# A change to a kernel

A Trainium2 kernel in Tile for eight cores. Each change is traced through the code before it is run; then its result is given, and at the end why.

## The inputs

From the reference program:

~~~python
D_MODEL = 1024
BATCH = 1
SEQ = 512
DEPTH = 1
DEC_BATCH = 1
DEC_SEQ = 512
PAST_LEN = 128
GRID_W = 64
POOL_WINDOWS = (2, 4, 8, 16)
POOL_GROUP = 128
POOL_WIDTH = POOL_GROUP * len(POOL_WINDOWS)
N_HEADS = 8
N_KV_HEADS = 2
HEAD_DIM = 64
Q_WIDTH = N_HEADS * HEAD_DIM
KV_WIDTH = N_KV_HEADS * HEAD_DIM
ROPE_THETA = 10000.0
Q_BLOCK = 128
IN_WIDTH = POOL_WIDTH + Q_WIDTH + 2 * KV_WIDTH + 2 * D_MODEL
N_KEYS = 128
N_EXPERTS = N_KEYS * N_KEYS
PEER_HEADS = 8
PEER_QDIM = 256
PEER_HALF = PEER_QDIM // 2
PEER_TOPK = 16
TOKEN_CHUNK = 128
EPS = 1e-6
kernel_name = "hybrid_pool_gqa_peer_encoder"
_drawn_inputs = setup_float32
def setup_float32(seed: int = 0) -> dict:
    key = jax.random.key(0)
    ks = jax.random.split(key, 17)
    f32 = jnp.float32
    nrm = lambda k, shape: jax.random.normal(k, shape, f32)
    return {
        "x_prompt": nrm(ks[0], (BATCH, SEQ, D_MODEL)),
        "x_sample": nrm(ks[1], (DEC_BATCH, DEC_SEQ, D_MODEL)),
        "g_mix": 1.0 + 0.05 * nrm(ks[2], (DEPTH, D_MODEL)),
        "w_in": nrm(ks[3], (DEPTH, D_MODEL, IN_WIDTH)) * D_MODEL ** -0.5,
        "pool_w": nrm(ks[4], (DEPTH, len(POOL_WINDOWS), POOL_GROUP, POOL_GROUP)) * POOL_GROUP ** -0.5,
        "pool_scale": 1.0 + 0.1 * nrm(ks[5], (DEPTH, POOL_WIDTH)),
        "q_norm": 1.0 + 0.05 * nrm(ks[6], (DEPTH, HEAD_DIM)),
        "k_norm": 1.0 + 0.05 * nrm(ks[7], (DEPTH, HEAD_DIM)),
        "w_pool_out": nrm(ks[8], (DEPTH, POOL_WIDTH, D_MODEL)) * POOL_WIDTH ** -0.5,
        "w_attn_out": nrm(ks[9], (DEPTH, Q_WIDTH, D_MODEL)) * Q_WIDTH ** -0.5,
        "w_out": nrm(ks[10], (DEPTH, D_MODEL, D_MODEL)) * D_MODEL ** -0.5,
        "g_ffn": 1.0 + 0.05 * nrm(ks[11], (DEPTH, D_MODEL)),
        "w_query": nrm(ks[12], (DEPTH, D_MODEL, PEER_HEADS * PEER_QDIM)) * D_MODEL ** -0.5,
        "sub_keys": nrm(ks[13], (DEPTH, PEER_HEADS, 2, N_KEYS, PEER_HALF)) * PEER_HALF ** -0.5,
        "expert_u": nrm(ks[14], (DEPTH, N_EXPERTS, D_MODEL)) * D_MODEL ** -0.5,
        "expert_v": nrm(ks[15], (DEPTH, N_EXPERTS, D_MODEL)) * 0.25,
        "g_final": 1.0 + 0.05 * nrm(ks[16], (D_MODEL,)),
    }
def setup_float32(seed=0):
    import zlib
    import numpy as np
    out = dict(_drawn_inputs(seed))
    spreads = {}
    factors = {'q_norm': 8.0, 'k_norm': 8.0}
    for name, (base, spread) in spreads.items():
        noise = np.random.default_rng([zlib.crc32(name.encode()), seed]).standard_normal(out[name].shape)
        drawn = base * np.exp(spread * noise) if base else spread * noise
        out[name] = __import__('jax').numpy.asarray(drawn.astype(out[name].dtype))
    for name, factor in factors.items():
        out[name] = (out[name] * factor).astype(out[name].dtype)
    return out
def setup_inputs():
    return {k: jnp.asarray(v).astype(jnp.bfloat16) for k, v in setup_float32(0).items()}
~~~

## The kernel

This version passes the check below.

~~~python
import numpy as np
import concourse.bass as bass
from concourse import mybir
from concourse.masks import make_identity
F32 = mybir.dt.float32
BF = mybir.dt.bfloat16
I32 = mybir.dt.int32
A = mybir.AluOpType
ACT = mybir.ActivationFunctionType
AX = mybir.AxisListType
RG = [list(range(8))]
EPS = 1e-6
NEG = -3.0e38
NU = 10
def input_shard_spec():
    c8 = ("core_a", "core_b", "hbm")
    return {"expert_u": (None, c8, None), "expert_v": (None, c8, None)}
def kernel(tc, ins, outs):
    import ml_dtypes
    nc = tc.nc
    pid = nc.sync.partition_id()
    gid = nc.gpsimd.partition_id()
    tid = nc.tensor.partition_id()
    rows = np.repeat(np.arange(8), 64)
    cols = np.tile(np.arange(64), 8)
    inv = 10000.0 ** (-np.arange(16, dtype=np.float64) / 16)
    ar, ac = rows[:, None] * inv, cols[:, None] * inv
    cos = np.concatenate([np.cos(ar), np.cos(ar), np.cos(ac), np.cos(ac)], 1)
    sin = np.concatenate([-np.sin(ar), np.sin(ar), -np.sin(ac), np.sin(ac)], 1)
    rope_np = np.stack([cos, sin], 1).reshape(4, 128, 2, 64).transpose(1, 2, 0, 3).astype(np.float32).copy()
    band = np.zeros((4, 512, 512), np.float64)
    tt = np.arange(512)
    for g, w in enumerate((2, 4, 8, 16)):
        lo = np.clip(tt - w // 2, 0, 512)
        hi = np.clip(tt + w - w // 2, 0, 512)
        for o in range(512):
            band[g, lo[o]:hi[o], o] += 1.0 / (hi[o] - lo[o])
            band[g, o, o] -= 1.0
    band_np = band.reshape(4, 4, 128, 512).transpose(0, 2, 1, 3).reshape(4, 128, 2048).astype(ml_dtypes.bfloat16)
    sel_np = np.zeros((8, 2), np.float32)
    sel_np[np.arange(8), np.arange(8) % 2] = 1.0
    rope_d = nc.inline_tensor(rope_np, name="ropetab")
    band_d = nc.inline_tensor(band_np, name="bandtab")
    sel_d = nc.inline_tensor(sel_np, name="seltab")
    blk_d = nc.inline_tensor(np.kron(np.eye(16), np.ones((4, 4))).astype(np.float32), name="blktab")
    x_in = [ins["x_prompt"], ins["x_sample"]]
    w_in = ins["w_in"][0].rearrange("(k p) c -> p k c", p=128)
    V, S, G, PE, SY = nc.vector, nc.scalar, nc.gpsimd, nc.tensor, nc.sync
    from contextlib import ExitStack
    with ExitStack() as es:
        main = es.enter_context(tc.sbuf_pool(name="main", bufs=1))
        psum = es.enter_context(tc.psum_pool(name="psum", bufs=1))
        def ps(shape, dt=F32, tag="mm", bufs=3):
            return psum.tile(shape, dt, tag=tag, bufs=bufs, name="ps_" + tag)
        def tp(shape, dt=BF):
            return psum.tile(shape, dt, tag="tp", bufs=2, name="ps_tp")
        def slot(tag, shape, name):
            return main.tile(shape, BF, tag=tag, bufs=1, name=name)
        ident = main.tile([128, 128], BF, name="ident")
        make_identity(nc, ident[:])
        iota_k = main.tile([128, 128], I32, name="iota_k")
        G.iota(iota_k[:], [[1, 128]], base=0, channel_multiplier=0)
        mhalf = main.tile([128, 16], F32, name="mhalf")
        G.memset(mhalf[:], -0.5)
        ET = mybir.EngineType
        p1 = tc.sbuf_pool(name="p1", bufs=1)
        P1 = p1.__enter__()
        xo = main.tile([128, 1024], BF, name="xo")
        gs_nat = P1.tile([16, 128], BF, name="gs_nat")
        rope_t = P1.tile([128, 2, 4, 64], F32, name="rope_t")
        gqk = P1.tile([128, 2, 64], BF, name="gqk")
        wraw = P1.tile([128, 8, 320], BF, tag="g5", name="wraw")
        sel = P1.tile([128, 2], F32, name="sel")
        grp = pid // 4
        pg = pid // 2
        xall = slot("sC0", [128, 8, 1024], "xall")
        xn = [xall[:, u, :] for u in range(8)]
        def load_x(u):
            SY.dma_start(out=xn[u], in_=x_in[u // 4][0, (u % 4) * 128:(u % 4 + 1) * 128, :])
        SY.dma_start(out=gs_nat[0:8, :], in_=ins["g_mix"][0].rearrange("(k p) -> k p", p=128))
        SY.dma_start(out=gs_nat[8:16, :], in_=ins["g_ffn"][0].rearrange("(k p) -> k p", p=128))
        load_x(0)
        SY.dma_start(out=wraw[:, :, 0:64], in_=w_in[:, :, bass.ds(pid * 64 + 512, 64)])
        SY.dma_start(out=wraw[:, :, 64:128], in_=w_in[:, :, bass.ds(grp * 64 + 1024, 64)])
        for u in range(1, 5):
            load_x(u)
        SY.dma_start(out=gqk[:, 0, :], in_=ins["q_norm"][0].partition_broadcast(128))
        SY.dma_start(out=gqk[:, 1, :], in_=ins["k_norm"][0].partition_broadcast(128))
        SY.dma_start(out=rope_t[:], in_=rope_d[:])
        load_x(5)
        load_x(6)
        load_x(7)
        SY.dma_start(out=wraw[:, :, 128:192], in_=w_in[:, :, bass.ds(grp * 64 + 1152, 64)])
        SY.dma_start(out=wraw[:, :, 192:320], in_=w_in[:, :, bass.ds(pg * 128, 128)])
        SY.dma_start(out=sel[:], in_=sel_d[bass.ds(pid, 1), :].squeeze(0).partition_broadcast(128))
        SY.dma_start(out=xo[0:64, :], in_=x_in[0][0, bass.ds(pid * 64, 64), :])
        SY.dma_start(out=xo[64:128, :], in_=x_in[1][0, bass.ds(pid * 64, 64), :])
        bandt = P1.tile([128, 4, 512], BF, tag="k4", name="bandt")
        pw = P1.tile([128, 128], BF, name="pw")
        pscb = P1.tile([128, 1], BF, name="pscb")
        wg = []
        for n in range(4):
            t = slot("u%d" % n, [128, 8, 512], "wg")
            SY.dma_start(out=t[:], in_=w_in[:, :, 1280 + n * 512:1280 + (n + 1) * 512])
            wg.append(t)
            if n == 0:
                SY.dma_start(out=bandt[:], in_=band_d[bass.ds(pg, 1)].squeeze(0).rearrange("p (t n) -> p t n", t=4))
                SY.dma_start(out=pw[:], in_=ins["pool_w"][0, bass.ds(pg, 1)].squeeze(0))
                SY.dma_start(out=pscb[:], in_=ins["pool_scale"][0, bass.ds(pg * 128, 128)].unsqueeze(1))
        un = {}
        def load_u(i):
            if i < 6:
                un[i] = unx[:, i, :]
            else:
                t = main.tile([128, 1024], BF, tag="un", bufs=4, name="un")
                un[i] = t[:]
            return SY.dma_start(out=un[i], in_=ins["expert_u"][0, i * 128:(i + 1) * 128, :])
        wap = slot("sA", [128, 8, 1024], "wap")
        SY.dma_start(out=wap[:, 0:4], in_=ins["w_attn_out"][0].rearrange("(g d) n -> d g n", d=128))
        SY.dma_start(out=wap[:, 4:8], in_=ins["w_pool_out"][0].rearrange("(g d) n -> d g n", d=128))
        wout = slot("sB", [128, 8, 1024], "wout")
        wq = []
        wq_v = ins["w_query"][0].rearrange("(k p) c -> p k c", p=128)
        mansched = tc.manual_schedule(engines={ET.PE, ET.DVE, ET.Activation, ET.SP, ET.Pool})
        mansched.__enter__()
        def warm(n):
            while n > 0:
                pt = ps([128, 8, 128], BF, tag="m1")
                for k in range(min(n, 8)):
                    PE.transpose(pt[:, k, :], ident[:], ident[:])
                n -= 8
        warm(16)
        xT = main.tile([128, 8, 1024], BF, tag="x16", name="xT")
        rx = P1.tile([128, 4, 8], F32, name="rx")
        vv = P1.tile([128, 8, 2, 64], BF, tag="sqv", name="vv")
        psel = P1.tile([128, 4, 128], BF, name="psel")
        fl = lambda ap: ap.rearrange("p t c -> p (t c)")
        def x_transpose(u):
            pt = tp([128, 8, 128])
            for k in range(8):
                PE.transpose(pt[:, k, :], xall[:, u, k * 128:(k + 1) * 128], ident[:])
            return pt
        def x_evac(u, pt, eng):
            (V.tensor_copy if eng is V else S.copy)(xT[:, :, u * 128:(u + 1) * 128], pt[:])
        def x_square(u):
            sq = P1.tile([128, 1024], BF, tag="sq", bufs=1, name="sq")
            S.activation(out=sq[:], in_=xn[u], func=ACT.Square, scale=1.0 / 32, accum_out=rx[:, 0, u:u + 1])
        def x_rms():
            G.tensor_tensor(out=rx[:, 2, :], in0=rx[:, 1, :], in1=mhalf[:, 0:8], op=A.pow)
        gcol = main.tile([128, 16], F32, name="gcol")
        whi = P1.tile([128, 8, 320], BF, name="whi")
        wlo = P1.tile([128, 8, 128], BF, tag="wl", name="wlo")
        wf = P1.tile([128, 8, 128], F32, tag="PT2", bufs=2, name="wf")
        tabs = P1.tile([128, 2, 4, 2, 64], F32, name="tabs")
        gf = P1.tile([128, 2, 64], F32, name="gf")
        def zqk(s):
            zq = ps([128, 4, 128], tag="m1")
            yield zq
            for t in range(4):
                u = s * 4 + t
                for k in range(8):
                    PE.matmul(zq[:, t, :], lhsT=xT[:, k, u * 128:(u + 1) * 128], rhs=whi[:, k, 0:128], start=(k == 0), stop=False)
                for k in range(8):
                    PE.matmul(zq[:, t, :], lhsT=xT[:, k, u * 128:(u + 1) * 128], rhs=wlo[:, k, :], start=False, stop=(k == 7))
                yield
        def gated_weights():
            V.tensor_tensor(out=wf[:], in0=wraw[:, :, 0:128], in1=gb(128), op=A.mult)
            V.tensor_copy(whi[:, :, 0:128], wf[:])
            V.tensor_tensor(out=wlo[:], in0=wf[:], in1=whi[:, :, 0:128], op=A.subtract)
        gb = lambda n: gcol[:, 0:8].unsqueeze(2).to_broadcast([128, 8, n])
        pts = {}
        gpt = ps([128, 16], BF, tag="m1")
        PE.transpose(gpt[:], gs_nat[:], ident[0:16, 0:16])
        V.tensor_copy(gcol[:], gpt[:])
        pts[0] = x_transpose(0)
        warm(16)
        x_square(0)
        x_evac(0, pts[0], V)
        gated_weights()
        pts[1] = x_transpose(1)
        warm(3)
        x_evac(1, pts[1], S)
        x_square(1)
        pts[2] = x_transpose(2)
        warm(4)
        x_evac(2, pts[2], V)
        pts[3] = x_transpose(3)
        x_evac(3, pts[3], S)
        S.activation(out=gf[:, 0, :], in_=gqk[:, 0, :], func=ACT.Copy, scale=0.125)
        S.copy(gf[:, 1, :], gqk[:, 1, :])
        x_square(2)
        for cq in range(2):
            G.tensor_tensor(out=tabs[:, 0, :, cq, :], in0=rope_t[:, 0], in1=gf[:, cq, :].unsqueeze(1).to_broadcast([128, 4, 64]), op=A.mult)
            for ab in range(2):
                o = tabs[:, 1, :, cq, :].rearrange("p t (h b d) -> p t h b d", h=2, b=2)[:, :, :, ab, :]
                i0 = rope_t[:, 1].rearrange("p t (h b d) -> p t h b d", h=2, b=2)[:, :, :, ab, :]
                i1 = gf[:, cq, :].rearrange("p (h b d) -> p h b d", h=2, b=2)[:, :, 1 - ab, :].unsqueeze(1).to_broadcast([128, 4, 2, 16])
                G.tensor_tensor(out=o, in0=i0, in1=i1, op=A.mult)
        G.tensor_tensor(out=whi[:, :, 128:320], in0=wraw[:, :, 128:320], in1=gb(192), op=A.mult)
        z0g = zqk(0)
        zq0 = next(z0g)
        next(z0g)
        pts[4] = x_transpose(4)
        x_evac(4, pts[4], V)
        next(z0g)
        pts[5] = x_transpose(5)
        x_evac(5, pts[5], V)
        x_square(3)
        next(z0g)
        pts[6] = x_transpose(6)
        x_evac(6, pts[6], V)
        next(z0g)
        x_square(4)
        V.tensor_scalar(out=rx[:, 1, 0:4], in0=rx[:, 0, 0:4], scalar1=EPS, scalar2=None, op0=A.add)
        pts[7] = x_transpose(7)
        x_evac(7, pts[7], V)
        cats, qkTs = [], []
        def rope_a(s, zq):
            t1 = P1.tile([128, 4, 128], F32, tag="t1", bufs=1, name="t1")
            t2 = P1.tile([128, 4, 128], F32, tag="t2", bufs=1, name="t2")
            t3 = P1.tile([128, 4, 128], F32, tag="xr", bufs=2, name="t3")
            nr = P1.tile([128, 3, 4, 2], F32, tag="nr", bufs=2, name="nr")
            S.activation(out=t3[:], in_=zq[:], func=ACT.Square, scale=0.125)
            V.tensor_tensor(out=t1[:], in0=zq[:], in1=tabs[:, 0].rearrange("p t c d -> p t (c d)"), op=A.mult)
            yield
            V.tensor_reduce(out=nr[:, 0].rearrange("p t c -> p (t c)"), in_=t3[:].rearrange("p t (c d) -> p (t c) d", c=2), axis=AX.X, op=A.add)
            V.scalar_tensor_tensor(out=nr[:, 1], in0=rx[:, 1, s * 4:s * 4 + 4].unsqueeze(2).to_broadcast([128, 4, 2]), scalar=EPS,
                                   in1=nr[:, 0], op0=A.mult, op1=A.add)
            G.tensor_tensor(out=nr[:, 2], in0=nr[:, 1], in1=mhalf[:, 0:8].rearrange("p (t c) -> p t c", c=2), op=A.pow)
            yield
            v5 = lambda ap: ap.rearrange("p t (c b d) -> p (t c) b d", c=4, b=2)
            for ab in range(2):
                V.tensor_tensor(out=v5(t2[:])[:, :, ab, :], in0=v5(zq[:])[:, :, 1 - ab, :],
                                in1=v5(tabs[:, 1].rearrange("p t c d -> p t (c d)"))[:, :, ab, :], op=A.mult)
            V.tensor_tensor(out=t1[:], in0=t1[:], in1=t2[:], op=A.add)
            yield t1, nr
        def rope_n(t1, nr):
            xr = P1.tile([128, 4, 128], F32, tag="xr", bufs=2, name="xr")
            V.tensor_tensor(out=xr[:].rearrange("p t (c d) -> p t c d", c=2), in0=t1[:].rearrange("p t (c d) -> p t c d", c=2),
                            in1=nr[:, 2].unsqueeze(3).to_broadcast([128, 4, 2, 64]), op=A.mult)
            yield
            cat = P1.tile([128, 3, 4, 2, 64], BF, tag="cat", bufs=2, name="cat")
            kx = xr[:, :, 64:128].unsqueeze(2).to_broadcast([128, 4, 2, 64])
            S.copy(cat[:, 1], kx)
            S.copy(cat[:, 0, :, 0, :], xr[:, :, 0:64])
            yield xr, cat, kx
        def rope_b(xr, cat, kx):
            V.tensor_tensor(out=cat[:, 2], in0=kx, in1=cat[:, 1], op=A.subtract)
            V.tensor_tensor(out=cat[:, 0, :, 1, :], in0=xr[:, :, 0:64], in1=cat[:, 0, :, 0, :], op=A.subtract)
        def rope_c(cat, fill=lambda i: None):
            qkT = P1.tile([128, 3, 512], BF, tag="qkT", bufs=2, name="qkT")
            for cq in (1, 2, 0):
                pt = tp([128, 4, 128])
                for t in range(4):
                    PE.transpose(pt[:, t, :], cat[:, cq, t].rearrange("p a d -> p (a d)"), ident[:])
                S.copy(qkT[:, cq, :], fl(pt[:]))
                fill(cq)
            return qkT
        def zv_mm(zv, us):
            for u in us:
                for k in range(8):
                    PE.matmul(zv[:, u, :], lhsT=xT[:, k, u * 128:(u + 1) * 128], rhs=whi[:, k, 128:192], start=(k == 0), stop=(k == 7))
        def zp_mm(zp, ks):
            for k in ks:
                PE.matmul(zp[:], lhsT=whi[:, k, 192:320], rhs=xT[:, k, bass.ds(tid % 2 * 512, 512)], start=(k == 0), stop=(k == 7))
        def zp_copy(zp):
            S.copy(zT[:], zp[:])
        def zp_t():
            pt = tp([128, 4, 128])
            for t in range(4):
                PE.transpose(pt[:, t, :], zT[:, t * 128:(t + 1) * 128], ident[:])
            return pt
        zT = P1.tile([128, 512], BF, tag="mg", bufs=2, name="zT")
        vs = P1.tile([128, 8, 64], BF, tag="vp0", name="vs")
        rsel = P1.tile([128, 2, 4], F32, tag="vp1", name="rsel")
        def zv_evac(zv):
            V.tensor_tensor(out=vs[:], in0=zv[:], in1=rx[:, 2, :].unsqueeze(2).to_broadcast([128, 8, 64]), op=A.mult)
            G.tensor_copy(vv[:], vs[:].unsqueeze(2).to_broadcast([128, 8, 2, 64]))
        def r_select():
            G.tensor_scalar(out=rsel[:, 0], in0=rx[:, 2, 0:4], scalar1=sel[:, 0:1], scalar2=None, op0=A.mult)
            G.tensor_scalar(out=rsel[:, 1], in0=rx[:, 2, 4:8], scalar1=sel[:, 1:2], scalar2=None, op0=A.mult)
            G.tensor_tensor(out=rsel[:, 0], in0=rsel[:, 0], in1=rsel[:, 1], op=A.add)
        def zp_evac(zp):
            for t in range(4):
                S.activation(out=psel[:, t, :], in_=zp[:, t, :], func=ACT.Copy, scale=rsel[:, 0, t:t + 1])
        send = P1.tile([128, 8, 3, 64], BF, name="send")
        PTs, sms, prs = {}, {}, {}
        scs, pts2_ = {}, {}
        def s_mm(s, t):
            sc = scs[s, t] = ps([128, 512])
            PE.matmul(sc[:], lhsT=qkTs[s][:, 0, t * 128:(t + 1) * 128], rhs=qkTs[s][:, 1, :], start=True, stop=False)
            PE.matmul(sc[:], lhsT=qkTs[s][:, 0, t * 128:(t + 1) * 128], rhs=qkTs[s][:, 2, :], start=False, stop=True)
        def s_ex(s, t):
            sc = scs[s, t]
            sm = P1.tile([128, 4], F32, tag="sm", bufs=4, name="sm")
            V.tensor_reduce(out=sm[:, 0:1], in_=sc[:], axis=AX.X, op=A.max, negate=True)
            pr = P1.tile([128, 512], BF, tag="pr", bufs=4, name="pr")
            S.activation(out=pr[:], in_=sc[:], func=ACT.Exp, bias=sm[:, 0:1], accum_out=sm[:, 1:2])
            sms[s, t], prs[s, t] = sm, pr
        def at_s(s, t):
            s_mm(s, t)
            s_ex(s, t)
        def at_n(s, t):
            sm, pr = sms[s, t], prs[s, t]
            V.reciprocal(sm[:, 2:3], sm[:, 1:2])
            V.tensor_scalar(out=pr[:], in0=pr[:], scalar1=sm[:, 2:3], scalar2=None, op0=A.mult)
        def t_tr(s, t):
            if s not in PTs:
                PTs[s] = P1.tile([128, 4, 512], BF, tag="PT2", bufs=2, name="PT")
            pt = pts2_[s, t] = tp([128, 4, 128])
            for kc in range(4):
                PE.transpose(pt[:, kc, :], prs[s, t][:, kc * 128:(kc + 1) * 128], ident[:])
        def t_cp(s, t, eng):
            (S.copy if eng is S else V.tensor_copy)(PTs[s][:, :, t * 128:(t + 1) * 128], pts2_[s, t][:])
        def at_pv(s):
            po = ps([128, 512])
            for kc in range(4):
                PE.matmul(po[:], lhsT=vv[:, s * 4 + kc].rearrange("p a d -> p (a d)"), rhs=PTs[s][:, kc, :], start=(kc == 0), stop=(kc == 3))
            return S.copy(send[:, :, s, :], po[:].rearrange("p (S c) -> p S c", S=8))
        rso = main.tile([128, 4], F32, name="rso")
        xoT = P1.tile([128, 8, 128], BF, tag="wl", name="xoT")
        tg = P1.tile([128, 4, 512], BF, tag="g5", name="tg")
        def own_t():
            for q in range(2):
                G.tensor_tensor(out=xoT[:, :, q * 64:q * 64 + 64], in0=xT[:, :, bass.ds(gid * 64 + q * 512, 64)], in1=gb(64), op=A.mult)
        def own_sq():
            sq = P1.tile([128, 1024], BF, tag="sq", bufs=1, name="sq")
            S.activation(out=sq[:], in_=xo[:], func=ACT.Square, scale=1.0 / 32, accum_out=rso[:, 0:1])
        def own_a():
            V.tensor_scalar(out=rso[:, 1:2], in0=rso[:, 0:1], scalar1=EPS, scalar2=None, op0=A.add)
            G.tensor_tensor(out=rso[:, 2:3], in0=rso[:, 1:2], in1=mhalf[:, 0:1], op=A.pow)
        def own_b():
            V.tensor_scalar(out=rso[:, 3:4], in0=rso[:, 2:3], scalar1=0.5, scalar2=None, op0=A.mult)
        pzs = {}
        def gate_k(n, ks):
            if 0 in ks:
                pzs[n] = ps([128, 512], tag="m1")
            for k in ks:
                PE.matmul(pzs[n][:], lhsT=xoT[:, k, :], rhs=wg[n][:, k, :], start=(k == 0), stop=(k == 7))
        def gate_mm(n, hf):
            gate_k(n, range(4 * hf, 4 * hf + 4))
        def gate_act(n):
            S.activation(out=tg[:, n, :], in_=pzs[n][:], func=ACT.Tanh, scale=rso[:, 3:4])
        z1g = zqk(1)
        zq1 = next(z1g)
        ra0 = rope_a(0, zq0)
        next(ra0)
        for u in range(5, 8):
            x_square(u)
        for _ in range(4):
            next(z1g)
        next(ra0)
        tn0 = next(ra0)
        own_t()
        V.tensor_scalar(out=rx[:, 1, 4:8], in0=rx[:, 0, 4:8], scalar1=EPS, scalar2=None, op0=A.add)
        ra1 = rope_a(1, zq1)
        rn0 = rope_n(*tn0)
        next(rn0)
        next(ra1)
        rc0 = next(rn0)
        zv = ps([128, 8, 64], tag="m1")
        zv_mm(zv, range(8))
        next(ra1)
        rope_b(*rc0)
        tn1 = next(ra1)
        qkTs.append(rope_c(rc0[1], lambda i: gate_k(0, {1: (0, 1), 2: (), 0: (2, 3, 4)}[i])))
        rn1 = rope_n(*tn1)
        next(rn1)
        s_mm(0, 0)
        s_mm(0, 1)
        x_rms()
        r_select()
        own_sq()
        rc1 = next(rn1)
        zp = ps([128, 512], tag="m1")
        zp_mm(zp, range(4))
        s_ex(0, 0)
        s_ex(0, 1)
        own_a()
        rope_b(*rc1)
        at_n(0, 0)
        s_mm(0, 2)
        qkTs.append(rope_c(rc1[1], lambda i: gate_k(0, {1: (), 2: (5, 6, 7), 0: ()}[i])))
        s_ex(0, 2)
        zv_evac(zv)
        s_mm(0, 3)
        t_tr(0, 0)
        at_n(0, 1)
        t_cp(0, 0, V)
        own_b()
        s_ex(0, 3)
        zp_mm(zp, (4, 5))
        t_tr(0, 1)
        at_n(0, 2)
        t_cp(0, 1, S)
        gate_act(0)
        s_mm(1, 0)
        s_ex(1, 0)
        zp_mm(zp, (6, 7))
        zp_copy(zp)
        t_tr(0, 2)
        t_cp(0, 2, V)
        s_mm(1, 1)
        s_ex(1, 1)
        s_mm(1, 2)
        at_n(0, 3)
        zp_evac(zp_t())
        gate_k(1, (0, 1, 2))
        s_ex(1, 2)
        t_tr(0, 3)
        at_n(1, 0)
        t_cp(0, 3, V)
        s_mm(1, 3)
        t_tr(1, 0)
        s_ex(1, 3)
        at_n(1, 1)
        t_cp(1, 0, V)
        at_pv(0)
        t_tr(1, 1)
        t_cp(1, 1, S)
        at_n(1, 2)
        pp = ps([128, 512], tag="m1")
        for t in range(4):
            PE.matmul(pp[:], lhsT=psel[:, t, :], rhs=bandt[:, t, :], start=(t == 0), stop=(t == 3))
        poolT = P1.tile([128, 512], BF, tag="mg", bufs=2, name="poolT")
        t_tr(1, 2)
        at_n(1, 3)
        t_cp(1, 2, V)
        S.copy(poolT[:], pp[:])
        t_tr(1, 3)
        t_cp(1, 3, V)
        psc = P1.tile([128, 1], F32, name="psc")
        V.tensor_copy(psc[:], pscb[:])
        pm = ps([128, 512], tag="m1")
        PE.matmul(pm[:], lhsT=pw[:], rhs=poolT[:], start=True, stop=True)
        sent = at_pv(1)
        V.tensor_scalar(out=send[:, :, 2, :], in0=pm[:].rearrange("p (S c) -> p S c", S=8), scalar1=psc[:], scalar2=None, op0=A.mult)
        recv = P1.tile([128, 8, 3, 64], BF, name="recv")
        with tc.collective(replica_groups=RG, shared_outs=[recv[:]], sems=1) as cc:
            inc = cc.remote_dma_broadcast_einops(recv[:].rearrange("p r j c -> p r (j c)"), send[:].rearrange("p r j c -> p r (j c)"),
                                                 remote_sem=cc.sems[0], rearrange="R p S c -> S p R c")
            cc.wait_inc(cc.sems[0], inc, acquire=[recv[:]])
        gate_k(1, (3, 4, 5, 6, 7))
        gate_act(1)
        for n in (2, 3):
            gate_mm(n, 0)
            gate_mm(n, 1)
            gate_act(n)
        ut = [slot("u%d" % n, [128, 4, 1024], "ut") for n in range(4)]
        def transpose_u(i, eng, tag="m1"):
            u_evac(i, u_tr(i, tag), eng)
        def u_tr(i, tag="m1"):
            pt = ps([128, 8, 128], BF, tag=tag)
            for k in range(8):
                PE.transpose(pt[:, k, :], (unx[:, i, k * 128:(k + 1) * 128] if i < 6 else un[i][:, k * 128:(k + 1) * 128]), ident[:])
            return pt
        def u_evac(i, pt, eng):
            (V.tensor_copy if eng is V else S.copy)(ut[i // 4][:, i % 4, :], pt[:].rearrange("p k j -> p (k j)"))
        unx = main.tile([128, 8, 1024], BF, tag="x16", name="unx")
        for i in range(6):
            load_u(i)
        kn = unx[:, 6:8, :].rearrange("p a (b c) -> p (a b) c", c=256)
        SY.dma_start(out=kn, in_=ins["sub_keys"][0].rearrange("h p (k j) d -> (p k) h (j d)", j=2))
        for i in range(6, 8):
            load_u(i)
        def load_after(ld, ev):
            tc.add_manual_dep(ld.ins, ev.ins.name, mybir.DependencyInfo(mybir.DependencyClass.Sync, mybir.DependencyReason.DATA), reason="after the exchange")
        for k in (0, 4):
            ld = SY.dma_start(out=wout[:, k:k + 4], in_=ins["w_out"][0].rearrange("(k p) n -> p k n", p=128)[:, k:k + 4])
            load_after(ld, sent)
        ra = P1.tile([128, 4, 128], BF, tag="vp0", name="ra")
        rm = P1.tile([128, 4, 128], BF, tag="vp1", name="rm")
        r4 = recv[:].rearrange("p (g b) j c -> p g b (j c)", b=2)
        V.tensor_copy(ra[0:64], r4[0:64, :, 0, 0:128])
        got = V.tensor_copy(ra[64:128], r4[64:128, :, 1, 0:128])
        S.copy(rm[:].rearrange("p g (b c) -> p g b c", b=2), r4[:, :, :, 128:192])
        mT = P1.tile([128, 8, 128], BF, tag="qkT", bufs=2, name="mT")
        x2 = main.tile([128, 1024], F32, name="x2")
        r2 = main.tile([128, 4], F32, name="r2")
        pas, pbs, pts2, mgs = [], [], [], []
        for n in range(2):
            nsl = slice(n * 512, (n + 1) * 512)
            tag = "mm" if n == 0 else "m1"
            pas.append(ps([128, 512], tag=tag))
            pbs.append(ps([128, 512], tag=tag))
            for g in range(4):
                PE.matmul(pas[n][:], lhsT=ra[:, g, :], rhs=wap[:, g, nsl], start=(g == 0), stop=(g == 3))
            for g in range(4):
                PE.matmul(pbs[n][:], lhsT=rm[:, g, :], rhs=wap[:, 4 + g, nsl], start=(g == 0), stop=(g == 3))
            mg = P1.tile([128, 512], BF, tag="mg", bufs=2, name="mg")
            m1 = P1.tile([128, 512], F32, tag="t1", bufs=1, name="m1")
            m2 = P1.tile([128, 512], F32, tag="t2", bufs=1, name="m2")
            V.scalar_tensor_tensor(out=m2[:], in0=tg[:, 2 + n, :], scalar=1.0, in1=pas[n][:], op0=A.add, op1=A.mult)
            V.scalar_tensor_tensor(out=m1[:], in0=tg[:, n, :], scalar=1.0, in1=pbs[n][:], op0=A.add, op1=A.mult)
            V.tensor_tensor(out=mg[:], in0=m1[:], in1=m2[:], op=A.add)
            mgs.append(mg)
        px = [ps([128, 512]), ps([128, 512], tag="m1")]
        def mg_t(n):
            pt = tp([128, 4, 128])
            for k in range(4):
                PE.transpose(pt[:, k, :], mgs[n][:, k * 128:(k + 1) * 128], ident[:])
            S.copy(mT[:, 4 * n:4 * n + 4, :], pt[:])
        def out_mm(m, n):
            for k in range(4 * n, 4 * n + 4):
                PE.matmul(px[m][:], lhsT=mT[:, k, :], rhs=wout[:, k, m * 512:(m + 1) * 512], start=(k == 0), stop=(k == 7))
        mg_t(0)
        out_mm(0, 0)
        mg_t(1)
        out_mm(1, 0)
        out_mm(0, 1)
        out_mm(1, 1)
        for n in range(2):
            nsl = slice(n * 512, (n + 1) * 512)
            V.scalar_tensor_tensor(out=x2[:, nsl], in0=px[n][:], scalar=0.5, in1=xo[:, nsl], op0=A.mult, op1=A.add)
            sq = P1.tile([128, 512], BF, tag="sq", bufs=1, name="sq")
            S.activation(out=sq[:], in_=x2[:, nsl], func=ACT.Square, scale=1.0 / 32, accum_out=r2[:, n:n + 1])
        V.tensor_scalar(out=r2[:, 2:3], in0=r2[:, 0:1], scalar1=r2[:, 1:2], scalar2=EPS, op0=A.add, op1=A.add)
        G.tensor_tensor(out=r2[:, 3:4], in0=r2[:, 2:3], in1=mhalf[:, 0:1], op=A.pow)
        keysT = main.tile([128, 16, 128], BF, tag="ky", name="keysT")
        def keys_t(b):
            pt = ps([128, 8, 128], BF)
            for j in range(8):
                PE.transpose(pt[:, j, :], kn[:, b * 4 + j // 2, (j % 2) * 128:(j % 2 + 1) * 128], ident[:])
            return pt
        def keys_evac(b, pt, engs):
            for j in range(2):
                (S.copy if engs[j] is S else V.tensor_copy)(keysT[:, b * 8:b * 8 + 8, :].rearrange("d (h p) (k j) -> d j h p k", p=2, j=2)[:, j],
                                                            pt[:].rearrange("d (h j) (p k) -> d j h p k", j=2, p=2)[:, j])
        h2T = main.tile([128, 8, 128], BF, name="h2T")
        h2ns = []
        pu = {i: u_tr(i) for i in range(3)}
        u_evac(1, pu[1], V)
        kt0 = keys_t(0)
        kt1 = keys_t(1)
        pu[3] = u_tr(3, "mm")
        u_evac(0, pu[0], S)
        for n in range(2):
            h2n = P1.tile([128, 512], BF, tag="mg", bufs=2, name="h2n")
            normed = V.tensor_scalar(out=h2n[:], in0=x2[:, n * 512:(n + 1) * 512], scalar1=r2[:, 3:4], scalar2=None, op0=A.mult)
            h2ns.append(h2n)
        pts3 = []
        for n in range(2):
            pt = tp([128, 4, 128])
            for k in range(4):
                PE.transpose(pt[:, k, :], h2ns[n][:, k * 128:(k + 1) * 128], ident[:])
            V.tensor_tensor(out=h2T[:, 4 * n:4 * n + 4, :], in0=pt[:], in1=gcol[:, 8 + 4 * n:12 + 4 * n].unsqueeze(2).to_broadcast([128, 4, 128]), op=A.mult)
        pu[4] = u_tr(4)
        pu[5] = u_tr(5)
        u_evac(2, pu[2], S)
        keys_evac(0, kt0, (S, S))
        keys_evac(1, kt1, (V, V))
        u_evac(3, pu[3], S)
        u_evac(4, pu[4], V)
        u_evac(5, pu[5], V)
        for hf in range(2):
            t = slot("sC%d" % hf, [128, 8, 1024], "wq")
            for c in range(2):
                SY.dma_start(out=t[:, :, c * 512:(c + 1) * 512], in_=wq_v[:, :, hf * 1024 + c * 512:hf * 1024 + (c + 1) * 512])
            wq.append(t)
        p1.__exit__(None, None, None)
        h2A = main.tile([128, 8, 8, 128], BF, tag="x16", name="h2A")
        with tc.collective(replica_groups=RG, shared_outs=[h2A[:]], sems=1) as cc:
            inc = cc.remote_dma_broadcast_einops(h2A[:].rearrange("p r k c -> p r (k c)"), h2T[:].rearrange("p k c -> p (k c)"),
                                                 remote_sem=cc.sems[0], repeat="R p c -> S p R c")
            cc.wait_inc(cc.sems[0], inc, acquire=[h2A[:]])
        P3 = es.enter_context(tc.sbuf_pool(name="p3", bufs=1, reuse_waits="tile"))
        qT = P3.tile([128, 16, 128], BF, tag="f4", name="qT")
        qn = P3.tile([128, 16, 128], BF, tag="qn", name="qn")
        sv = P3.tile([128, 16, 16], F32, name="sv")
        def q_mm(b):
            pq = ps([128, 512])
            for k in range(8):
                PE.matmul(pq[:], lhsT=h2T[:, k, :], rhs=wq[b // 2][:, k, (b % 2) * 512:(b % 2 + 1) * 512], start=(k == 0), stop=(k == 7))
            return S.copy(qn[:, b * 4:b * 4 + 4, :].rearrange("p h d -> p (h d)"), pq[:])
        def q_t(b):
            pt = tp([128, 4, 128])
            for j in range(4):
                PE.transpose(pt[:, j, :], qn[:, b * 4 + j, :], ident[:])
            S.copy(qT[:, b * 4:b * 4 + 4, :], pt[:])
        def q_score(b):
            pq = ps([128, 4, 128])
            for j in range(4):
                hp = b * 4 + j
                PE.matmul(pq[:, j, :], lhsT=qT[:, hp, :], rhs=keysT[:, hp, :], start=True, stop=True)
            pk = P3.tile([128, 4, 128], F32, tag="pk", bufs=2, name="pk")
            V.scalar_tensor_tensor(out=pk[:].bitcast(I32), in0=pq[:].bitcast(I32), scalar=-128, in1=iota_k[:].unsqueeze(1).to_broadcast([128, 4, 128]),
                                   op0=A.bitwise_and, op1=A.bitwise_or)
            for j in range(4):
                hp = b * 4 + j
                V.max(out=sv[:, hp, 0:8], in_=pk[:, j, :])
                V.match_replace(out=pk[:, j, :], in_to_replace=sv[:, hp, 0:8], in_values=pk[:, j, :], imm_value=NEG)
                V.max(out=sv[:, hp, 8:16], in_=pk[:, j, :])
        hid = [slot("sA", [128, 16, 512], "hid"), slot("sB", [128, 16, 512], "hid")]
        Gr = [slot("sC%d" % s, [128, 8, 16, 64], "Gr") for s in range(2)]
        def mm1(g):
            i, s = divmod(g, 2)
            if s == 0 and 2 <= i < 10:
                transpose_u(i + 6, S)
            pa = ps([128, 512], tag="m1")
            for k in range(8):
                PE.matmul(pa[:], lhsT=ut[i // 4][:, i % 4, k * 128:(k + 1) * 128], rhs=h2A[:, :, k, s * 64:s * 64 + 64], start=(k == 0), stop=(k == 7))
            S.activation(out=hid[s][:, i, :], in_=pa[:], func=ACT.Gelu)
        q0 = q_mm(0)
        transpose_u(6, V)
        transpose_u(7, V)
        for i in range(8, 16):
            load_after(load_u(i), q0)
        q_mm(1)
        q_t(0)
        q_mm(2)
        q_score(0)
        q_t(1)
        q_mm(3)
        q_score(1)
        q_t(2)
        mm1(0)
        q_score(2)
        q_t(3)
        mm1(1)
        q_score(3)
        mansched.__exit__(None, None, None)
        mansched = tc.manual_schedule(engines={ET.PE, ET.Activation})
        mansched.__enter__()
        for g in range(2, 8):
            mm1(g)
        mm1_next = 10
        svv = sv[:].rearrange("p (h c) a -> p h c a", c=2)
        idx = P3.tile([128, 2, 8, 16], I32, name="idx")
        dd = P3.tile([128, 2, 8, 16], F32, name="dd")
        svc = P3.tile([128, 2, 8, 16], F32, name="svc")
        for c in range(2):
            V.tensor_scalar(out=idx[:, c], in0=svv[:, :, c, :].bitcast(I32), scalar1=127, scalar2=(7 if c == 0 else 0),
                            op0=A.bitwise_and, op1=A.logical_shift_left)
            V.tensor_scalar(out=svc[:, c].bitcast(I32), in0=svv[:, :, c, :].bitcast(I32), scalar1=-128, scalar2=None, op0=A.bitwise_and)
            V.tensor_tensor(out=dd[:, c], in0=svc[:, c], in1=svc[:, c, :, 0:1].to_broadcast([128, 8, 16]), op=A.subtract)
        V.tensor_scalar(out=dd[:, 0], in0=dd[:, 0], scalar1=-1.0, scalar2=None, op0=A.add)
        cand = P3.tile([128, 8, 50], F32, name="cand")
        cij = P3.tile([128, 8, 50], I32, name="cij")
        off = 0
        for a, nb in enumerate([16, 8, 5, 4, 3, 2, 2, 2]):
            V.tensor_tensor(out=cand[:, :, off:off + nb], in0=dd[:, 0, :, a:a + 1].to_broadcast([128, 8, nb]), in1=dd[:, 1, :, 0:nb], op=A.add)
            G.tensor_tensor(out=cij[:, :, off:off + nb], in0=idx[:, 0, :, a:a + 1].to_broadcast([128, 8, nb]), in1=idx[:, 1, :, 0:nb], op=A.add)
            off += nb
        V.tensor_tensor(out=cand[:, :, 42:50], in0=dd[:, 0, :, 8:16], in1=dd[:, 1, :, 0:1].to_broadcast([128, 8, 8]), op=A.add)
        G.tensor_tensor(out=cij[:, :, 42:50], in0=idx[:, 0, :, 8:16], in1=idx[:, 1, :, 0:1].to_broadcast([128, 8, 8]), op=A.add)
        V.scalar_tensor_tensor(out=cand[:].bitcast(I32), in0=cand[:].bitcast(I32), scalar=-16384, in1=cij[:], op0=A.bitwise_and, op1=A.bitwise_or)
        ts = P3.tile([128, 8, 16], F32, name="ts")
        for h in range(8):
            V.max(out=ts[:, h, 0:8], in_=cand[:, h, :])
            V.match_replace(out=cand[:, h, :], in_to_replace=ts[:, h, 0:8], in_values=cand[:, h, :], imm_value=NEG)
            V.max(out=ts[:, h, 8:16], in_=cand[:, h, :])
        ge = P3.tile([128, 8, 16], F32, name="ge")
        one = main.tile([128, 1], F32, name="one")
        G.memset(one[:], 1.0)
        S.activation(out=ge[:], in_=ts[:], func=ACT.Exp, bias=one[:])
        mm1(8)
        mm1(9)
        gz = P3.tile([128, 2, 8], F32, name="gz")
        V.tensor_reduce(out=gz[:, 0, :], in_=ge[:], axis=AX.X, op=A.add)
        V.reciprocal(gz[:, 1, :], gz[:, 0, :])
        gij = P3.tile([128, 3, 128], BF, name="gij")
        V.tensor_tensor(out=gij[:, 2, :].rearrange("p (h k) -> p h k", h=8), in0=ge[:], in1=gz[:, 1, :].unsqueeze(2).to_broadcast([128, 8, 16]), op=A.mult)
        ij = P3.tile([128, 2, 128], I32, name="ij")
        tsi = ts[:].rearrange("p h k -> p (h k)").bitcast(I32)
        V.tensor_scalar(out=ij[:, 0, :], in0=tsi, scalar1=16383, scalar2=7, op0=A.bitwise_and, op1=A.logical_shift_right)
        V.tensor_scalar(out=ij[:, 1, :], in0=tsi, scalar1=127, scalar2=None, op0=A.bitwise_and)
        V.tensor_copy(gij[:, 0:2, :], ij[:])
        pt = tp([128, 3, 128])
        for c in range(3):
            PE.transpose(pt[:, c, :], gij[:, c, :], ident[:])
        gT = P3.tile([128, 3, 128], BF, name="gT")
        V.tensor_copy(gT[:], pt[:])
        NCH = 8
        iot = P3.tile([128, 128, NCH], BF, name="iot")
        G.iota(iot[:], [[1, 128], [0, NCH]], base=0, channel_multiplier=0, allow_small_or_imprecise_dtypes=True)
        Gs = [P3.tile([128, 8, 16, 64], BF, tag="w16b", bufs=2, name="Gs") for _ in range(2)]
        for s in range(2):
            for q in range(64 // NCH):
                c0 = s * 64 + q * NCH
                oab = P3.tile([128, 2, 128, NCH], BF, tag="o4", bufs=2, name="oab")
                oa, ob = oab[:, 0], oab[:, 1]
                bc = lambda x: gT[:, x, c0:c0 + NCH].unsqueeze(1).to_broadcast([128, 128, NCH])
                V.tensor_tensor(out=ob, in0=iot[:], in1=bc(1), op=A.is_equal)
                V.tensor_tensor(out=oa, in0=iot[:], in1=bc(0), op=A.is_equal)
                (G if q % 4 else V).tensor_tensor(out=oa, in0=oa, in1=bc(2), op=A.mult)
                for _ in range(2 if s == 0 and q == 0 else 1):
                    mm1(mm1_next)
                    mm1_next += 1
                for e in range(NCH // 4):
                    pgt = ps([128, 4, 128])
                    for c in range(4):
                        PE.matmul(pgt[:, c, :], lhsT=ob[:, :, e * 4 + c], rhs=oa[:, :, e * 4 + c], start=True, stop=True)
                    dst = Gs[s][:].rearrange("p S i c -> p (S i) c")[:, :, q * NCH + e * 4:q * NCH + e * 4 + 4]
                    src = pgt[:].rearrange("p c i -> p i c")
                    S.copy(dst, src)
            with tc.collective(replica_groups=RG, shared_outs=[Gr[s][:]], sems=1) as cc:
                inc = cc.remote_dma_broadcast_einops(Gr[s][:].rearrange("p r i c -> p r (i c)"), Gs[s][:].rearrange("p r i c -> p r (i c)"),
                                                     remote_sem=cc.sems[0], rearrange="R p S c -> S p R c")
                cc.wait_inc(cc.sems[0], inc, acquire=[Gr[s][:]])
        while mm1_next < 32:
            mm1(mm1_next)
            mm1_next += 1
        mansched.__exit__(None, None, None)
        vt = [slot("u%d" % n, [128, 4, 1024], "vt") for n in range(4)]
        for n in range(4):
            SY.dma_start(out=vt[n][:], in_=ins["expert_v"][0, n * 512:(n + 1) * 512, :].rearrange("(i j) n -> j i n", j=128))
        gfin = P3.tile([128, 1024], BF, name="gfin")
        SY.dma_start(out=gfin[:], in_=ins["g_final"][:].partition_broadcast(128))
        yall = main.tile([128, 8, 1024], BF, tag="x16", name="yall")
        acc = P3.tile([128, 1024], BF, tag="pk", bufs=2, name="acc")
        yn = P3.tile([128, 1024], BF, tag="pk", bufs=2, name="yn")
        x3 = P3.tile([128, 1024], F32, tag="f4", name="x3")
        r3 = P3.tile([128, 4], F32, name="r3")
        epst = P3.tile([128, 2], F32, name="epst")
        G.memset(epst[:, 0:1], EPS)
        accl = main.tile([64, 2, 256], BF, tag="un", bufs=4, name="accl")
        ynl = main.tile([64, 2, 256], BF, tag="un", bufs=4, name="ynl")
        x3l = P3.tile([64, 2, 256], F32, tag="qn", name="x3l")
        x2l = main.tile([64, 2, 256], F32, tag="ky", name="x2l")
        r3l = P3.tile([64, 2, 4], F32, name="r3l")
        gl = P3.tile([64, 256], BF, name="gl")
        for l in range(2):
            SY.dma_start(out=x2l[:, l, :], in_=x2[96 + 16 * l:112 + 16 * l, :])
        SY.dma_start(out=gl[:], in_=ins["g_final"][:].partition_broadcast(16))
        blk = P3.tile([64, 64], F32, name="blk")
        SY.dma_start(out=blk[:], in_=blk_d[:])
        def finish_rows(hs):
            for n in range(2):
                nsl = slice(n * 512, (n + 1) * 512)
                got = V.tensor_tensor(out=x3[hs, nsl], in0=x2[hs, nsl], in1=acc[hs, nsl], op=A.add)
                S.activation(out=yn[hs, nsl], in_=x3[hs, nsl], func=ACT.Square, scale=1.0 / 32, accum_out=r3[hs, n:n + 1])
            V.tensor_scalar(out=r3[hs, 2:3], in0=r3[hs, 0:1], scalar1=r3[hs, 1:2], scalar2=EPS, op0=A.add, op1=A.add)
            G.tensor_tensor(out=r3[hs, 3:4], in0=r3[hs, 2:3], in1=mhalf[hs, 0:1], op=A.pow)
            V.tensor_tensor(out=x3[hs, :], in0=x3[hs, :], in1=gfin[hs, :], op=A.mult)
            yield got
            V.tensor_scalar(out=yn[hs, 0:512], in0=x3[hs, 0:512], scalar1=r3[hs, 3:4], scalar2=None, op0=A.mult)
            S.activation(out=yn[hs, 512:1024], in_=x3[hs, 512:1024], func=ACT.Copy, scale=r3[hs, 3:4])
            yield
        def finish_last(l):
            got = V.tensor_tensor(out=x3l[:, l], in0=x2l[:, l], in1=accl[:, l], op=A.add)
            S.activation(out=ynl[:, l], in_=x3l[:, l], func=ACT.Square, scale=1.0 / 32, accum_out=r3l[:, l, 0:1])
            V.tensor_tensor(out=x3l[:, l], in0=x3l[:, l], in1=gl[:], op=A.mult)
            pr_ = ps([64, 1])
            PE.matmul(pr_[:], lhsT=blk[:], rhs=r3l[:, l, 0:1], start=True, stop=True)
            S.activation(out=r3l[:, l, 3:4], in_=pr_[:], func=ACT.Sqrt, bias=epst[0:64, 0:1])
            V.reciprocal(r3l[:, l, 2:3], r3l[:, l, 3:4])
            V.tensor_scalar(out=ynl[:, l], in0=x3l[:, l], scalar1=r3l[:, l, 2:3], scalar2=None, op0=A.mult)
            return got
        def reduce_last(part, l):
            reduce_rows(part.rearrange("p (b n) -> p b n", b=4), accl[:, l], pat="R (S c) b n -> S (c b) n")
        def share_last(l):
            with tc.collective(replica_groups=RG, shared_outs=[yln[:, l]], sems=1, stream="share") as cc:
                inc = cc.remote_dma_broadcast_einops(yln[:, l], ynl[:, l], remote_sem=cc.sems[0], repeat="R p n -> S p R n")
                cc.wait_inc(cc.sems[0], inc, acquire=[yln[:, l]])
            def store(after):
                st = SY.dma_start(out=outs[1][0].rearrange("(r c) (b n) -> c b r n", r=8, b=4)[32 + 16 * l:48 + 16 * l], in_=yln[:, l])
                if after is not None:
                    tc.add_manual_dep(st.ins, after.ins.name, mybir.DependencyInfo(mybir.DependencyClass.Sync, mybir.DependencyReason.DATA), reason="after the reduction in flight")
            return store
        hgs, parts = {}, {}
        def gated(s, q):
            hv = hid[s][:].rearrange("p i (r c) -> p i r c", r=8)[:, :, :, q * 16:q * 16 + 16]
            gv = Gr[s][:].rearrange("p r i c -> p i r c")[:, :, :, q * 16:q * 16 + 16]
            hg = P3.tile([128, 16, 8, 16], BF, tag="o4", bufs=2, name="hg")
            got = V.tensor_tensor(out=hg[:], in0=hv, in1=gv, op=A.mult)
            hgs[s, q] = hg
            return got
        def mm2(s, q, part, t, rows=None, last=None, last_at=None):
            po = [ps([128, 512], tag="m1"), ps([128, 512])]
            order = [(n, i) for n in range(2) for i in range(16)]
            if (s, q) == (0, 0):
                order = [(n, i) for i0 in (0, 12) for n in range(2) for i in range(i0, 12 if i0 == 0 else 16)]
            got = None
            for n, i in order:
                PE.matmul(po[n][:], lhsT=hgs[s, q][:, i, :, :].rearrange("p r c -> p (r c)"), rhs=vt[i // 4][:, i % 4, n * 512:(n + 1) * 512], start=(i == 0), stop=(i == 15))
                if (n, i) == (0, 15):
                    S.copy(part[:, t, 0:512], po[0][:])
                if (n, i) == (1, last_at):
                    got = last()
            if rows is not None:
                fin = finish_rows(rows)
                got = next(fin)
            if last_at is not None:
                evac = S.copy(part[:, t, 512:1024], po[1][:])
                return evac
            if q == 2 and s == 1:
                S.copy(part[:, t, 512:768], po[1][:, 0:256])
                V.tensor_copy(part[:, t, 768:1024], po[1][:, 256:512])
            else:
                V.tensor_copy(part[:, t, 512:1024], po[1][:])
            if rows is not None:
                next(fin)
            return got
        def reduce_rows(part, dst, pat="R (S c) t n -> S (t c) n"):
            with tc.collective(replica_groups=RG, shared_outs=[dst], shared_ins=[part], sems=1) as cc:
                inc = cc.remote_dma_broadcast_einops(dst, part, remote_sem=cc.sems[0], reduce=pat, op=A.add)
                cc.wait_inc(cc.sems[0], inc, acquire=[dst], acquire_for_writing=[part])
        def share(src, dst, s, c0, cn):
            with tc.collective(replica_groups=RG, shared_outs=[dst], sems=1, stream="share") as cc:
                inc = cc.remote_dma_broadcast_einops(dst, src, remote_sem=cc.sems[0], repeat="R p n -> S p R n")
                cc.wait_inc(cc.sems[0], inc, acquire=[dst])
            def store(after):
                st = SY.dma_start(out=outs[s][0].rearrange("(r c) n -> c r n", r=8)[c0:c0 + cn], in_=dst)
                tc.add_manual_dep(st.ins, after.ins.name, mybir.DependencyInfo(mybir.DependencyClass.Sync, mybir.DependencyReason.DATA), reason="after the reduction in flight")
            return store
        def new_part(nq):
            return P3.tile([128, nq, 1024], BF, tag="w16b", bufs=2, name="part")
        mansched = tc.manual_schedule(engines={ET.PE, ET.DVE, ET.Activation, ET.Pool, ET.SP})
        mansched.__enter__()
        h0, h1 = slice(0, 64), slice(64, 96)
        gated(0, 0)
        gated(0, 1)
        p0 = new_part(4)
        mm2(0, 0, p0, 0)
        g02 = gated(0, 2)
        table = S.activation(out=epst[:, 1:2], in_=epst[:, 0:1], func=ACT.Sqrt)
        load_after(table, g02)
        mm2(0, 1, p0, 1)
        gated(0, 3)
        mm2(0, 2, p0, 2)
        gated(1, 0)
        mm2(0, 3, p0, 3)
        gated(1, 1)
        reduce_rows(p0[:], acc[h0, :])
        p1_ = new_part(2)
        mm2(1, 0, p1_, 0, rows=h0)
        gated(1, 2)
        st0 = share(yn[h0, :], yall[h0], 0, 0, 64)
        mm2(1, 1, p1_, 1)
        reduce_rows(p1_[:], acc[h1, :])
        st0(gated(1, 3))
        y1 = slot("sA", [128, 8, 1024], "y1")
        yln = main.tile([64, 2, 8, 256], BF, tag="sC0", name="yln")
        p2 = new_part(1)
        mm2(1, 2, p2, 0, rows=h1)
        reduce_last(p2[:, 0, :], 0)
        st1 = share(yn[h1, :], y1[h1], 1, 0, 32)
        p3 = new_part(1)
        fl0 = []
        evac = mm2(1, 3, p3, 0, last=lambda: fl0.append(finish_last(0)), last_at=4)
        st1(fl0[0])
        st2 = share_last(0)
        reduce_last(p3[:, 0, :], 1)
        st2(evac)
        finish_last(1)
        share_last(1)(None)
        mansched.__exit__(None, None, None)
~~~

## The check

Each version is built for the chip and then run in the instruction-level simulator with its race detector on. The run must end, and the outputs must be finite and agree with the reference within bounds. A version can fail by a data race, a semaphore race, a deadlock, NaN or inf, wrong values, a read of memory that it has not written, or a refusal by the build. The simulator fills memory that was never written with NaN and refuses most reads of bytes that still belong to an earlier tile. Tile gives a tile its slot at its first write; tiles of one tag take their slots in the order in which the code first writes them, while other ready work may be reordered; a deadlock over slots is found when the kernel is built.

## Change 1, to the kernel above

~~~diff
--- before.py
+++ after.py
@@ -135,8 +135,8 @@
         vv = P1.tile([128, 8, 2, 64], BF, tag="sqv", name="vv")
         psel = P1.tile([128, 4, 128], BF, name="psel")
         fl = lambda ap: ap.rearrange("p t c -> p (t c)")
-        def x_transpose(u):
-            pt = tp([128, 8, 128])
+        def x_transpose(u, tag="tp"):
+            pt = tp([128, 8, 128]) if tag == "tp" else ps([128, 8, 128], BF)
             for k in range(8):
                 PE.transpose(pt[:, k, :], xall[:, u, k * 128:(k + 1) * 128], ident[:])
             return pt
@@ -156,7 +156,7 @@
         def zqk(s):
             zq = ps([128, 4, 128], tag="m1")
             yield zq
-            for t in range(4):
+            for t in (0, 1, 2, 3):
                 u = s * 4 + t
                 for k in range(8):
                     PE.matmul(zq[:, t, :], lhsT=xT[:, k, u * 128:(u + 1) * 128], rhs=whi[:, k, 0:128], start=(k == 0), stop=False)
@@ -196,24 +196,14 @@
                 i0 = rope_t[:, 1].rearrange("p t (h b d) -> p t h b d", h=2, b=2)[:, :, :, ab, :]
                 i1 = gf[:, cq, :].rearrange("p (h b d) -> p h b d", h=2, b=2)[:, :, 1 - ab, :].unsqueeze(1).to_broadcast([128, 4, 2, 16])
                 G.tensor_tensor(out=o, in0=i0, in1=i1, op=A.mult)
-        G.tensor_tensor(out=whi[:, :, 128:320], in0=wraw[:, :, 128:320], in1=gb(192), op=A.mult)
         z0g = zqk(0)
         zq0 = next(z0g)
-        next(z0g)
-        pts[4] = x_transpose(4)
-        x_evac(4, pts[4], V)
-        next(z0g)
-        pts[5] = x_transpose(5)
-        x_evac(5, pts[5], V)
+        for _ in range(4):
+            next(z0g)
         x_square(3)
-        next(z0g)
-        pts[6] = x_transpose(6)
-        x_evac(6, pts[6], V)
-        next(z0g)
-        x_square(4)
         V.tensor_scalar(out=rx[:, 1, 0:4], in0=rx[:, 0, 0:4], scalar1=EPS, scalar2=None, op0=A.add)
-        pts[7] = x_transpose(7)
-        x_evac(7, pts[7], V)
+        for u in range(4, 8):
+            pts[u] = x_transpose(u, "tp" if u < 6 else "mm")
         cats, qkTs = [], []
         def rope_a(s, zq):
             t1 = P1.tile([128, 4, 128], F32, tag="t1", bufs=1, name="t1")
@@ -341,45 +331,55 @@
             gate_k(n, range(4 * hf, 4 * hf + 4))
         def gate_act(n):
             S.activation(out=tg[:, n, :], in_=pzs[n][:], func=ACT.Tanh, scale=rso[:, 3:4])
+        ra0 = rope_a(0, zq0)
+        next(ra0)
+        x_evac(5, pts[5], S)
+        next(ra0)
+        x_evac(4, pts[4], V)
+        tn0 = next(ra0)
+        G.tensor_tensor(out=whi[:, :, 128:320], in0=wraw[:, :, 128:320], in1=gb(192), op=A.mult)
+        x_evac(6, pts[6], V)
         z1g = zqk(1)
         zq1 = next(z1g)
-        ra0 = rope_a(0, zq0)
-        next(ra0)
-        for u in range(5, 8):
+        for _ in range(3):
+            next(z1g)
+        for u in range(4, 6):
             x_square(u)
-        for _ in range(4):
-            next(z1g)
-        next(ra0)
-        tn0 = next(ra0)
+        rn0 = rope_n(*tn0)
+        next(rn0)
+        x_evac(7, pts[7], V)
+        next(z1g)
+        rc0 = next(rn0)
+        x_square(6)
+        x_square(7)
+        rope_b(*rc0)
         own_t()
         V.tensor_scalar(out=rx[:, 1, 4:8], in0=rx[:, 0, 4:8], scalar1=EPS, scalar2=None, op0=A.add)
         ra1 = rope_a(1, zq1)
-        rn0 = rope_n(*tn0)
-        next(rn0)
         next(ra1)
-        rc0 = next(rn0)
         zv = ps([128, 8, 64], tag="m1")
-        zv_mm(zv, range(8))
+        qkTs.append(rope_c(rc0[1], lambda i: zv_mm(zv, {1: range(2), 2: range(2, 4), 0: ()}[i])))
         next(ra1)
-        rope_b(*rc0)
-        tn1 = next(ra1)
-        qkTs.append(rope_c(rc0[1], lambda i: gate_k(0, {1: (0, 1), 2: (), 0: (2, 3, 4)}[i])))
-        rn1 = rope_n(*tn1)
-        next(rn1)
         s_mm(0, 0)
         s_mm(0, 1)
+        tn1 = next(ra1)
+        zv_mm(zv, range(4, 8))
+        rn1 = rope_n(*tn1)
+        s_ex(0, 0)
         x_rms()
+        next(rn1)
         r_select()
-        own_sq()
+        s_mm(0, 2)
+        gate_k(0, (0, 1, 2))
         rc1 = next(rn1)
+        s_ex(0, 1)
         zp = ps([128, 512], tag="m1")
         zp_mm(zp, range(4))
-        s_ex(0, 0)
-        s_ex(0, 1)
+        own_sq()
         own_a()
         rope_b(*rc1)
         at_n(0, 0)
-        s_mm(0, 2)
+        gate_k(0, (3, 4))
         qkTs.append(rope_c(rc1[1], lambda i: gate_k(0, {1: (), 2: (5, 6, 7), 0: ()}[i])))
         s_ex(0, 2)
         zv_evac(zv)
~~~

### Trace

**1. The hunks.**
- `x_transpose` gains a `tag`. "tp" gives the tp ring (2 banks); anything else gives `ps([128, 8, 128], BF)`, the "mm" ring (3 banks).
- `zqk`: `range(4)` becomes `(0, 1, 2, 3)`, the same values.
- Block around `z0g`: the Pool write of `whi[:, :, 128:320]`, the evacuations of units 4 to 7 and `x_square(4)` leave. Transposes 4 to 7 follow `zqk(0)`, 6 and 7 in mm.
- Main block: `rope_a(0)` runs before `zqk(1)`. The evacuations, the Pool write, `x_square`, `own_t`, `zv_mm`, `s_mm`, `s_ex`, `gate_k` and `own_sq` are re-ordered. The tags touched include tp, mm, m1, xr, t1, t2, nr, cat, qkT, wl, g5, sq, sm, pr.

**2. Generator counts.** Does `zqk(0)` still compute four rows? The first `next` yields `zq`. Then `for _ in range(4): next(z0g)` runs t = 0, 1, 2, 3. It reads xT units 0 to 3, evacuated earlier in the code by V, S, V, S. For `zqk(1)` there is `next` for `zq1`, three more (u = 4, 5, 6), then one after `x_evac(7, pts[7], V)` (u = 7). Units 5, 4 and 6 are evacuated above `z1g = zqk(1)`. Every column of xT is written before its matmul in trace order, so Tile sees the dependency.

**3. Units complete?** Squares: 0, 1, 2 above, 3 after z0, then `range(4, 6)`, 6 and 7. That is 0 to 7 once each. `rx[:, 1, 0:4]` is formed after square 3. `rx[:, 1, 4:8]` is formed after `x_square(7)` and before the second `next(ra1)` that reads it. `x_rms()` reads all eight columns later still. Nothing unwritten is read here.

**4. tp ring.** pts 4 and 5 take the two slots after pts 2 and 3 were evacuated. `x_evac(5, ..., S)` and `x_evac(4, ..., V)` both precede the next tp tile, the first `pt` of `rope_c`. Their out-of-order release does no harm: neither evacuation waits on anything issued later on S or V.

**5. mm ring.** First writes in order: pts6, pts7, sc(0,0), sc(0,1), sc(0,2), sc(0,3). With three banks, sc(0,0) takes the third. sc(0,1) needs pts6 free, which `x_evac(6, pts[6], V)` gives long before. sc(0,2) needs pts7, which `x_evac(7, ...)` gives before the last `next(z1g)`. sc(0,3) needs sc(0,0), read by `s_ex(0, 0)`, which now precedes it. Could PE block on a slot whose freeing V work sits behind PE's own later output? Before x_evac(7), V performs rope 0's ops and the `rn0` multiply. These need zq0, tabs and the Pool power, none from later PE work. No cycle. The tile is 8 × 128 × 2 = 2048 bytes, one bank, and the transpose output is bf16 like its input.

**6. m1 ring.** Order: warm tiles and gpt, then zq0, zq1, zv, pz0, zp, pz1. pz0 needs zq0, last read by the third `next(ra0)`. zp needs zq1, last read by the third `next(ra1)` at `tn1`, and `gate_k(0, (0, 1, 2))` and `zp_mm` both come after it. pz1 needs a slot that `zv_evac(zv)` frees earlier in the trace. It holds.

**7. Open accumulation groups.** `zv_mm` is now split into u = 0–1, 2–3 and 4–7, with transposes and `s_mm` between. Does a start flag destroy a partial sum? Per the Trainium skill's page on PSUM, `first_mm` clears bits over its own 2 KiB bank and quadrants, never data. Each u finishes k = 0 to 7 before the next starts, and the interleaved work is in other banks. pz0 gets k = 0,1,2, then 3,4, then 5,6,7: all eight, start at 0, stop at 7, alone in its bank.

**8. Single-buffer SBUF tags.**
- t1: `t1_0` is last read by the `next(rn0)` multiply. `t1_1` is first written at the first `next(ra1)`, later. t2_0 is consumed at `tn0`, and t2_1 is written at `tn1`.
- xr (2 slots): t3_0, xr_0, t3_1, xr_1. t3_1 needs t3_0, reduced at the second `next(ra0)`. xr_1, written by `next(rn1)`, needs xr_0, whose last reader is `rope_b(*rc0)`, traced earlier.
- wl: `xoT` follows `wlo`, read by every row of `zqk(1)`. `own_t()` comes after the fourth row is issued, so the release has all its readers in front of it.
- g5: `tg` follows `wraw`, last read by the moved Pool multiply, long before `gate_act(0)`.

**9. Moved Pool write.** Who writes `whi[:, :, 128:320]` before its first read? The Pool multiply now stands after `tn0`. Its first readers are `zv_mm` inside `rope_c` and later `zp_mm`. The earlier `zqk` matmuls read only columns 0 to 127, which V wrote in `gated_weights`. On the Pool queue it waits behind the rope power, which needs only V work already issued.

**10. Scores and queries.** `s_mm(0, 0)` uses `qkTs[0]`, appended just above, and `cat[:, 2]` comes from `rope_b(*rc0)` above that. `s_mm(0, 2)` appears once, its old call being replaced by `gate_k(0, (3, 4))`; `s_ex(0, 2)` follows it. `s_ex(0,0)` and `s_ex(0,1)` precede `at_n(0, 0)` and `at_n(0, 1)`. pr and sm have four buffers, and the fifth pair belongs to `s_ex(1, 0)`, after `t_tr(0, 0)` as the unchanged tail has it.

**11. own path.** `own_t()` reads xT at a register offset over all columns, after all eight evacuations, and `gate_k(0, ...)` reads xoT after it. `own_sq()` precedes `own_a()`, then `own_b()`, then `gate_act(0)`. The sq tag is written by ScalarE alone.

**12. Operands and collisions.** `x_evac(5, ..., S)` copies PSUM to SBUF on ScalarE, which may read PSUM. Pool touches only SBUF operands. zq0 is read by both S and V; the dependency is per tile and bank and both accesses are traced on one tile, so they are ordered. No new raw semaphore appears.

**13. Weighing.** No operation is lost or doubled, no arithmetic alters, and each ring's release precedes its reuse in trace order on all five fixed queues. The riskiest access is the sharing of the mm ring between pts6/pts7 and the first scores. It is closed by `x_evac(6, pts[6], V)` and `x_evac(7, pts[7], V)`, which come before `s_mm(0, 0)`. The forecast is a pass.

Verdict before the run: it passes the check (chance of passing: 91 in 100).

### Result

The version passed the check.

## Why change 1 passed

A near version read memory that it had not written, or went out of bounds:

~~~text
concourse.bass_interp.WorkerFailure: Worker process crashed during simulation: 1 (exit code 1), 2 (exit code 1), 3 (exit code 1), 4 (exit code 1), 5 (exit code 1), 6 (exit code 1), 7 (exit code 1), 8 (exit code 1)
Worker 1 raised RuntimeError: Attempt to read data for sbuf tensor xT_183 (id: 25) accessed memory that's uninitialized
(The other workers' errors are in this exception's `raised`, and on stderr.)
~~~

From that version to this one:

~~~diff
--- before.py
+++ after.py
@@ -342,5 +342,5 @@
         z1g = zqk(1)
         zq1 = next(z1g)
-        for _ in range(4):
+        for _ in range(3):
             next(z1g)
         for u in range(4, 6):
@@ -349,4 +349,5 @@
         next(rn0)
         x_evac(7, pts[7], V)
+        next(z1g)
         rc0 = next(rn0)
         x_square(6)
~~~

The place most easily broken is the last row of `zqk(1)`. For t = 3, u = 4 + 3 = 7, and its matmuls read `xT[:, k, 896:1024]`, which only `x_evac(7, pts[7], V)` writes. Tile derives dependencies from accesses in traced order, so the write must be traced before the read; a read traced first does not wait for it.

Here `for _ in range(3): next(z1g)` issues u = 4, 5 and 6, whose evacuations (5, 4, 6) all stand above `z1g = zqk(1)`. The separate `next(z1g)` comes directly after `x_evac(7, pts[7], V)`.

The near version looped `range(4)` before that evacuation, so row u = 7 was traced ahead of the write of its columns. The simulator, which fills unwritten memory with NaN, refused: "sbuf tensor xT_183 ... accessed memory that's uninitialized". The message names the tensor, not the columns; the two differing lines and the indices pin unit 7. The rule that the access order in the code fixes the dependency comes from Tile's tracking; the refusal comes from the message.

The original kernel was protected because `x_evac(7, pts[7], V)` stood before `z1g = zqk(1)`.

On a chip. No chip run of this version is shown, and a pass in the simulator leaves that open.

The trace in hindsight. The forecast was right. Step 2 decided it: it counted three rows, then the fourth after `x_evac(7, pts[7], V)`, which is exactly the order that the near version lacked. Step 13 ranked the mm ring as the riskiest access instead; the near version broke on xT.

Step 5's "which `x_evac(7, ...)` gives before the last `next(z1g)`" is true: that evacuation stands directly above that `next`. Step 8's "t1_0 is last read by the `next(rn0)` multiply" recounts correctly.

The pass settles the slot order of tp, mm and m1 in the build, and the first reads of `whi[:, :, 128:320]` in the simulator. No step rested on left-out lines.

To carry over. When evacuations are moved past a generator that issues matmuls row by row, count each `next` and check that the columns its row reads are written above it in the code.
